# A change to a kernel

A Trainium2 kernel in raw Bass for eight cores. Each change is traced through the code before it is run; then its result is given, and at the end why.

## The inputs

From the reference program:

~~~python
D_MODEL = 1024
BATCH = 8
SEQ = 2048
DEPTH = 1
DEC_BATCH = 128
DEC_SEQ = 8
EPS = 1e-5
W_MIX = D_MODEL
W_CONV = W_MIX // 2
W_SSM = W_MIX - W_CONV
CONV_W = 3
SSM_H = 16
N_GROUPS = W_SSM // SSM_H
STATE_P = 64
D_FF = ((8 * D_MODEL // 3 + 255) // 256) * 256
def setup_inputs(seed: int = 0) -> dict:
    key = jax.random.key(seed)
    ks = jax.random.split(key, 26)
    nrm = jax.random.normal
    lam_im_base = math.pi * jnp.arange(STATE_P, dtype=jnp.float32)
    return {
        'x_prompt': nrm(ks[0], (BATCH, SEQ, D_MODEL), jnp.float32),
        'x_sample': nrm(ks[1], (DEC_BATCH, DEC_SEQ, D_MODEL), jnp.float32),
        'cache_conv': nrm(ks[2], (DEPTH, DEC_BATCH, CONV_W - 1, W_CONV), jnp.float32),
        'state_ssm_re': 0.5 * nrm(ks[3], (DEPTH, DEC_BATCH, N_GROUPS, STATE_P), jnp.float32),
        'state_ssm_im': 0.5 * nrm(ks[4], (DEPTH, DEC_BATCH, N_GROUPS, STATE_P), jnp.float32),
        'norm_mix': 1.0 + 0.02 * nrm(ks[5], (DEPTH, D_MODEL), jnp.float32),
        'w_in': nrm(ks[6], (DEPTH, D_MODEL, 3 * W_CONV + W_SSM), jnp.float32) * D_MODEL ** -0.5,
        'conv_w': nrm(ks[7], (DEPTH, CONV_W, W_CONV), jnp.float32) * CONV_W ** -0.5,
        'ssm_lam_re': -0.5 + 0.01 * nrm(ks[8], (DEPTH, N_GROUPS, STATE_P), jnp.float32),
        'ssm_lam_im': lam_im_base + 0.01 * nrm(ks[9], (DEPTH, N_GROUPS, STATE_P), jnp.float32),
        'ssm_log_dt': jax.random.uniform(ks[10], (DEPTH, N_GROUPS), jnp.float32,
                                         minval=math.log(1e-3), maxval=math.log(1e-1)),
        'ssm_b_re': nrm(ks[11], (DEPTH, N_GROUPS, STATE_P, SSM_H), jnp.float32) * (2 * SSM_H) ** -0.5,
        'ssm_b_im': nrm(ks[12], (DEPTH, N_GROUPS, STATE_P, SSM_H), jnp.float32) * (2 * SSM_H) ** -0.5,
        'ssm_c_re': nrm(ks[13], (DEPTH, N_GROUPS, SSM_H, STATE_P), jnp.float32) * STATE_P ** -0.5,
        'ssm_c_im': nrm(ks[14], (DEPTH, N_GROUPS, SSM_H, STATE_P), jnp.float32) * STATE_P ** -0.5,
        'ssm_d': nrm(ks[15], (DEPTH, W_SSM), jnp.float32),
        'w_glu': nrm(ks[16], (DEPTH, W_SSM, W_SSM), jnp.float32) * W_SSM ** -0.5,
        'b_glu': 0.01 * nrm(ks[17], (DEPTH, W_SSM), jnp.float32),
        'w_out': nrm(ks[18], (DEPTH, W_MIX, D_MODEL), jnp.float32) * W_MIX ** -0.5,
        'norm_ffn': 1.0 + 0.02 * nrm(ks[19], (DEPTH, D_MODEL), jnp.float32),
        'w_gate': nrm(ks[20], (DEPTH, D_MODEL, D_FF), jnp.float32) * D_MODEL ** -0.5,
        'w_up': nrm(ks[21], (DEPTH, D_MODEL, D_FF), jnp.float32) * D_MODEL ** -0.5,
        'w_down': nrm(ks[22], (DEPTH, D_FF, D_MODEL), jnp.float32) * D_FF ** -0.5,
        'norm_final': 1.0 + 0.02 * nrm(ks[23], (D_MODEL,), jnp.float32),
    }
~~~

## The kernel

This version passes the check below. Parts that the changes do not touch are left out, as marked.

~~~python
import math
from contextlib import ExitStack
from itertools import cycle
import numpy as np
import concourse.bass as bass
import concourse.mybir as mybir
from concourse.bass_utils import run_bass_kernel_spmd
F32 = mybir.dt.float32
BF16 = mybir.dt.bfloat16
AF = mybir.ActivationFunctionType
ALU = mybir.AluOpType
MUL, ADD, SUB = ALU.mult, ALU.add, ALU.subtract
NCORES = 8
D = 1024
DFF = 2816
NF = 22
EPS = 1e-5
NPOS = 2176
NTILE = 17
NC_ = 272
NCP = 256
INV2PI = 1.0 / (2.0 * math.pi)
TWO_PI = 6.2831845
MAGIC = 12582912.0
O_LR, O_LI, O_LD = 0, 16, 32
O_I9, O_DREP = 48, 64
NPT = 128
O_BR, O_BI, O_CR, O_CI = 128, 384, 640, 896
NPB = 1152
A_BG, A_CW, A_M, A_EPS, A_HPI, A_IOTA = 0, 4, 16, 18, 19, 20
NPA = 276
CH5 = [(lo, min(lo + 436, NPOS)) for lo in range(0, NPOS, 436)]
W_ORDER = [12, 13, 14, 15, 8, 4, 9, 5, 0, 10, 6, 1, 11, 7, 2, 3]
NWI = 6
SLOT = {m: n % NWI for n, m in enumerate(W_ORDER)}
class Sig:
    def __init__(self, sem, at, known):
        self.sem = sem
        self.at = at
        self.known = known
        self.n = 0
    def up(self, key, by=1):
        self.n += by
        self.at[key] = self.n
        return by
    def __call__(self, key):
        return self.sem, self.at[key] if self.known else 1
class Banks:
    def __init__(self):
        self.holder = [None] * 8
        self.of = {}
    def turn(self, b, key, sig, by):
        was = self.holder[b]
        self.holder[b] = (sig, by)
        self.of[key] = b
        return [] if was is None else [was[0](was[1])]
def build_nc():
    counts = {}
    program(counts, False)
    return program(counts, True)
def program(counts, known):
    nc = bass.Bass("TRN2", target_bir_lowering=False)
    dt_in = lambda n, s: nc.dram_tensor(n, s, F32, kind="ExternalInput").ap()
    dt_out = lambda n, s: nc.dram_tensor(n, s, F32, kind="ExternalOutput").ap()
# ... lines 65 to 69 left out
    g1_d = dt_in("g1", [D])
    g2_d = dt_in("g2", [D])
    g3_d = dt_in("g3", [D])
    win_d = dt_in("win", [16, 128, 1024])
# ... lines 74 to 81 left out
    x1_s = nc.dram_tensor("x1_s", [NPOS, D], F32, kind="Internal").ap()
    with ExitStack() as st, nc.allow_non_contiguous_dma(reason="small param layouts"):
        base = (nc.sbuf_base + 63) // 64 * 64
        room = nc.sbuf_usable_end - base - 64
        st.enter_context(nc.sbuf_tensor("slab", [128, room // 4], F32))
        T = lambda name, off, shape, dt=F32: nc.alloc_sbuf_tensor_at(name, list(shape), dt, offset=base + off)
        PSUM = st.enter_context(nc.psum_tensor("PSUM", [128, 8, 512], F32))
        def sig(name):
            return Sig(st.enter_context(nc.semaphore("s_" + name)), counts.setdefault(name, {}), known)
        XT = T("XT", 0, [128, 8, NPOS], BF16)
        MIX = [T("MIX%d" % k, 34816 + k * 4352, [128, NPOS], BF16) for k in range(8)]
        UB = [T("UB%d" % j, 69632 + j * 4352, [128, NPOS], BF16) for j in range(4)]
        BLT = T("BLT", 87040, [128, 4, 8, 2, 128], BF16)
        WOUT = [T("WOUT%d" % k, o, [128, D], BF16) for k, o in enumerate(
            (133888, 135936, 137984, 140032, 162560 + 4 * 2048, 162560 + 5 * 2048, 162560 + 2 * 2048, 112128))]
        VX = [T("VX%d" % i, 103424 + i * 10880, [128, 10, NC_]) for i in range(2)]
        XR = [T("XR%d" % i, o, [128, D]) for i, o in enumerate((
# ... lines 99 to 101 left out
        XN = [T("XN%d" % i, o, [128, D], BF16) for i, o in enumerate((119808, 121856, 158944, 192384))]
        ZR = [T("Z%d" % i, 125184 + i * 4352, [128, 2, 4, NC_], BF16) for i in range(2)]
        IDF = T("IDF", 123904, [128, 2, 128])
        G1B = T("G1B", 125184, [128, D])
        BDR = T("BDR", 67584, [128, 16, 32])
        NBDI = T("NBDI", 61472 + 2048, [128, 16, 32])
        COS = [T("COS%d" % i, 133888 + i * 8192, [128, 4, NCP]) for i in range(2)]
        SIN = [T("SIN%d" % i, 133888 + i * 8192 + 4096, [128, 4, NCP]) for i in range(2)]
# ... lines 110 to 112 left out
        PARP = T("PARP", 152320, [128, NPB - NPT])
        WIN = [T("WIN%d" % i, 162560 + i * 2048, [128, 8, 128], BF16) for i in range(NWI)]
        WGLU = T("WGLU", 162560, [128, 4, 512], BF16)
        KT = T("KT", 174848, [128, 4, 8, 128], BF16)
        CH = T("CH", 183040, [128, 16, 8, 2, 32], BF16)
        CA = [T("CA0", 60928, [128, 8, NC_])] * 3 + [T("CA3", 103424, [128, 8, NC_])]
        ZN = T("ZN", 150272 + 8192, [128, 2, 16, 16])
        GT = [T("GT%d" % i, 125184 + i * 1024, [128, 436], BF16) for i in range(4)]
        G2B = T("G2B", 69632, [128, D])
        JNK0 = T("JNK0", 67584, [128, D], BF16)
        PB = [T("PB%d" % i, o, [128, 8, 16, 16]) for i, o in enumerate((133888, 142080, 87040, 95232))]
        TB = [T("TB%d" % i, o, [128, 4112], BF16) for i, o in enumerate((53248, 183040))]
        CLR = T("CLR", 34816, [128, 16, 9, 16])
        CLI = T("CLI", 34816 + 9216, [128, 16, 9, 16])
        CLP = T("CLP", 143104, [128, 16, 9, 16])
        q_off = [61472]
        m_off = [199424]
        def qt(name, n=256):
            t = T(name, q_off[0], [128, n])
            q_off[0] += n * 4
            return t
        def mt(name, shape, dt=F32):
            n = 2 if dt == BF16 else 4
            for s in shape[1:]:
                n *= s
            t = T(name, m_off[0], shape, dt)
            m_off[0] = (m_off[0] + n + 31) // 32 * 32
            return t
        bbr, bbi, qb, qd = (qt(n) for n in ("bbr", "bbi", "qb", "qd"))
        PART = mt("PART", [128, NPT])
        PARA = mt("PARA", [128, NPA])
        H0 = mt("H0", [128, 2, 16, 16])
        XC = [mt("XC%d" % i, [128, 436]) for i in range(2)]
        CCH = mt("CCH", [128, 4, 2, 16])
        OSC = mt("OSC", [128, 4, 2, 17])
        IDB = mt("IDB", [128, 128], BF16)
        IDH = [T("IDH%d" % i, 65568 + 256 * i, [128, 128], BF16) for i in range(2)]
        SS = [mt("SS%d" % i, [128, NTILE]) for i in range(3)]
        RS = [mt("RS%d" % i, [128, NTILE]) for i in range(3)]
        L9R = mt("L9R", [128, 16, 9])
        L9I = mt("L9I", [128, 16, 9])
        RR = mt("RR", [128, 16])
        F8 = mt("F8", [128, 16])
        ZPO = mt("ZPO", [128, 2, 16])
# ... lines 157 to 159 left out
        ACT_ = [T("ACT%d" % f, 34816 + f * 4352, [128, NPOS], BF16) for f in range(NF)]
        WD = [T("WD%d" % f, 130560 + f * 2048, [128, D], BF16) for f in range(NF)]
        WGU = [T("WGU%d" % i, 175616 + i * 4096, [128, 2, 8, 128], BF16) for i in range(3)]
        SIL = [T("SIL%d" % i, 187904 + i * 1792, [128, 436]) for i in range(2)]
        G3B = T("G3B", 191488, [128, D])
        X1R = [T("X1R%d" % i, i * 4096, [128, D]) for i in range(4)]
        YO = [T("YO%d" % i, 16384 + i * 4096, [128, D]) for i in range(3)]
        JNK = T("JNK", 28672, [128, D], BF16)
        LDX = [sig("ldx%d" % i) for i in range(10)]
        LDX2 = [sig("ldx2_%d" % i) for i in range(8)]
        LDPT, LDPA, LDG1, LDPP, LDPC, LDH0, LDCC, LDG2, LDG3 = (
            sig(n) for n in ("ldpt", "ldpa", "ldg1", "ldpp", "ldpc", "ldh0", "ldcc", "ldg2", "ldg3"))
        LDW = [sig("ldw%d" % i) for i in range(NWI)]
        LDGLU, LDWO, LDWD = sig("ldglu"), sig("ldwo"), sig("ldwd")
        LDGU = [sig("ldgu%d" % i) for i in range(3)]
        STX = [sig("stx%d" % i) for i in range(8)]
        LDX1 = [sig("ldx1_%d" % i) for i in range(4)]
        STY = [sig("sty%d" % i) for i in range(3)]
        STO = sig("sto")
        TR, PJ, BTP, KTM, EP, ES, YP, GL, WO, GU, DN = (
            sig(n) for n in ("tr", "pj", "btp", "ktm", "ep", "es", "yp", "gl", "wo", "gu", "dn"))
        PA, SQ, RT, XTA, UBA, MKA, KTA, TBA, XCA, HAL, CAA, GEL, ZHA, SGA, SLA = (
            sig(n) for n in ("pa", "sq", "rt", "xta", "uba", "mka", "kta", "tba", "xca", "hal", "caa", "gel",
                             "zha", "sga", "sla"))
        PV, RCP, XNV, XTV, VXV, LV, TPV, MXV, ZNV, GTV, X1V, ACV, Y1V, YOV, KTV, TBV = (
            sig(n) for n in ("pv", "rcp", "xnv", "xtv", "vxv", "lv", "tpv", "mxv", "znv", "gtv", "x1v",
                             "acv", "y1v", "yov", "ktv", "tbv"))
        PP, CHP = (sig(n) for n in ("pp", "chp"))
        BK = Banks()
        pt_ = lambda o, n: PART[:, o:o + n]
        pp_ = lambda o, n: PARP[:, o - NPT:o - NPT + n]
        HPI = PARA[:, A_HPI:A_HPI + 1]
        IOTA = PARA[:, A_IOTA:A_IOTA + NCP]
        M_ = [PARA[:, A_M:A_M + 1], PARA[:, A_M + 1:A_M + 2]]
# ... lines 194 to 199 left out
        tbo = lambda r: TB[r][:, 16:].rearrange("p (m c) -> p m c", c=32)[:, :, 0:16]
        pbo = lambda n: PB[n][:, :, :, :].rearrange("p q a h -> p (q a) h")
        b8 = lambda t: w16(t).unsqueeze(1).to_broadcast([128, 8, 16, 16])
        b16 = lambda t: t[:, :].unsqueeze(2).to_broadcast([128, 16, 16])
        h16 = lambda o: pp_(o, 256).rearrange("p (a h) -> p a h", h=16)
        w16 = lambda t: t[:, :].rearrange("p (a h) -> p a h", h=16)
        c4 = lambda o: h16(o).unsqueeze(2).to_broadcast([128, 16, 9, 16])
        l4 = lambda t: t[:, :, :].unsqueeze(3).to_broadcast([128, 16, 9, 16])
        kv = lambda b: PSUM[:, b, :].rearrange("p (j s h) -> p j s h", j=4, s=8)
        idf, idg = IDF[:, 0, :], IDF[:, 1, :]
        caf = [t[:, :, :].rearrange("p s c -> p (s c)") for t in CA]
        flat = lambda v: v[:, :, :].rearrange("p s c -> p (s c)")
        xt_sig = lambda ci, t, hh: XTV if hh == 1 and (ci == 1 or t % 2) else XTA
        ub_sig = lambda j: UBA
        last_q = lambda t: min(q for q in range(5) if CH5[q][1] >= (t + 1) * 128)
        need_t = lambda q: (CH5[q][1] + 127) // 128
        def tensor(e):
            eight = cycle(range(8))
            four = cycle(range(4))
            def tr(ci, t):
                i = t % 4
                e.wait_ge(*XNV((ci, t)))
                if ci == 0 and t == 0:
                    e.wait_ge(*PP("idb"))
                for hh in range(2):
                    b = next(eight)
                    for w in BK.turn(b, ("tr", ci, t, hh), xt_sig(ci, t, hh), (ci, t, hh)):
                        e.wait_ge(*w)
                    for kk in range(4):
                        k = hh * 4 + kk
                        mm = e.matmul(PSUM[:, b, kk * 128:(kk + 1) * 128], lhsT=XN[i][:, k * 128:(k + 1) * 128],
                                      rhs=IDB[:, :], start=True, stop=True)
                    mm.then_inc(TR.sem, TR.up((ci, t, hh)))
            def xt_ready(ci, q):
                t = need_t(q) - 1
                e.wait_ge(*XTA((ci, t, 0)))
                e.wait_ge(*xt_sig(ci, t, 1)((ci, t, 1)))
                if t > 0:
                    e.wait_ge(*xt_sig(ci, t - 1, 1)((ci, t - 1, 1)))
            def proj(ring, m, q, by, key):
                lo, hi = CH5[q]
                i = SLOT[m]
                b = next(ring)
                if q == 0:
                    e.wait_ge(*LDW[i](m))
                for w in BK.turn(b, ("pj", m, q), by, key):
                    e.wait_ge(*w)
                for k in range(8):
                    mm = e.matmul(PSUM[:, b, 0:hi - lo], lhsT=WIN[i][:, k, :], rhs=XT[:, k, lo:hi],
                                  start=(k == 0), stop=(k == 7))
                mm.then_inc(PJ.sem, PJ.up((m, q)))
            def cx(j, q):
                proj(four, 8 + j, q, XCA, (j, q))
                proj(four, 4 + j, q, VXV, (j, q))
            def bm(j):
                e.wait_ge(*TPV((j, 0)))
                for q in range(5):
                    proj(four, j, q, MXV, (j, q))
            def e_prompt(j):
                e.wait_ge(*MKA((j, 3)))
                e.wait_ge(*ub_sig(j)((j, 4)))
                for k in range(4):
                    for w in BK.turn(4 + k, ("e", j, k), LV, ("s2", j, k // 2)):
                        e.wait_ge(*w)
                for ri in range(2):
                    for s in range(8):
                        for k in range(4):
                            mm = e.matmul(PSUM[:, 4 + k, ri * NCP:(ri + 1) * NCP],
                                          lhsT=BLT[32 * k:32 * k + 32, j, 7 - s, ri, :],
                                          rhs=UB[j][32 * k:32 * k + 32, s * NC_:s * NC_ + NCP],
                                          start=(s == 0), stop=(s == 7), tile_position=(32 * k, 0),
                                          skip_group_check=True)
                mm.then_inc(EP.sem, EP.up(j))
            def e_sample():
                for k in range(4):
                    for w in BK.turn(4 + k, ("es", k), ZNV, "last"):
                        e.wait_ge(*w)
                for j in range(4):
                    for ri in range(2):
                        col = (ri * 4 + j) * 16
                        for s in range(8):
                            for k in range(4):
                                mm = e.matmul(PSUM[:, 4 + k, col:col + 16],
                                              lhsT=BLT[32 * k:32 * k + 32, j, 7 - s, ri, :],
                                              rhs=UB[j][32 * k:32 * k + 32, s * NC_ + NCP:(s + 1) * NC_],
                                              start=(s == 0), stop=(s == 7), tile_position=(32 * k, 0),
                                              skip_group_check=True)
                mm.then_inc(ES.sem, ES.up("es"))
            def b_table(j, ring):
                e.wait_ge(*PV("tb1"))
# ... lines 290 to 301 left out
            def k_table():
                b = next(four)
                for w in BK.turn(b, "kt", KTA, "last"):
                    e.wait_ge(*w)
# ... lines 306 to 314 left out
                mm.then_inc(KTM.sem, KTM.up("kt"))
            def y_out(j, ring):
                z = ZR[j % 2]
                e.wait_ge(*LV(("p1", j, 1)))
                e.wait_ge(*ZHA(("h", j)))
                if j == 0:
                    e.wait_ge(*KTA("last"))
                    e.wait_ge(*CHP("last"))
                for s in range(8):
                    b = next(ring)
                    for w in BK.turn(b, ("y", j, s), GEL, (j, s)):
                        e.wait_ge(*w)
                    for tau in range(s + 1):
                        e.matmul(PSUM[:, b, 0:NC_], lhsT=KT[:, j, tau, :],
                                 rhs=UB[j][:, (s - tau) * NC_:(s - tau + 1) * NC_], start=(tau == 0), stop=False,
                                 skip_group_check=True)
                    for ri in range(2):
                        for k in range(4):
                            mm = e.matmul(PSUM[32 * k:32 * k + 32, b, 0:NC_], lhsT=CH[:, 4 * j + k, s, ri, :],
                                          rhs=z[:, ri, k, :], start=False, stop=(ri == 1),
                                          tile_position=(0, 32 * k), skip_group_check=True)
                    mm.then_inc(YP.sem, YP.up((j, s)))
            def glu(q):
                lo, hi = CH5[q]
                e.wait_ge(*GEL((3, (hi - 1) // NC_)))
                for m in range(4):
                    b = next(eight)
                    for w in BK.turn(b, ("gl", q, m), SGA, (q, m)):
                        e.wait_ge(*w)
                    for k in range(4):
                        mm = e.matmul(PSUM[:, b, 0:hi - lo], lhsT=WGLU[:, k, m * 128:(m + 1) * 128],
                                      rhs=MIX[4 + k][:, lo:hi], start=(k == 0), stop=(k == 3))
                    mm.then_inc(GL.sem, GL.up((q, m)))
            def w_out(t):
                e.wait_ge(*GTV((last_q(t), 3)))
                for half in range(2):
                    b = next(eight)
                    for w in BK.turn(b, ("wo", t, half), X1V, (t, half)):
                        e.wait_ge(*w)
                    for k in range(8):
                        mm = e.matmul(PSUM[:, b, :], lhsT=MIX[k][:, t * 128:(t + 1) * 128],
                                      rhs=WOUT[k][:, half * 512:(half + 1) * 512], start=(k == 0), stop=(k == 7))
                    mm.then_inc(WO.sem, WO.up((t, half)))
# ... lines 358 to 387 left out
                xt_ready(0, q)
                for j in range(4):
                    proj(eight, 12 + j, q, ub_sig(j), (j, q))
            b_table(0, eight)
            e_prompt(0)
            k_table()
            for q in range(5):
                cx(0, q)
                if q < 3:
                    b_table(q + 1, four)
            for i in range(4):
                if i:
                    bm(i - 1)
                    y_out(i - 1, four)
                if i < 3:
                    for q in range(4):
                        cx(i + 1, q)
                    e_prompt(i + 1)
                    cx(i + 1, 4)
            e_sample()
            y_out(3, four)
            bm(3)
            e.wait_ge(*LDGLU(3))
            for q in range(5):
                glu(q)
            e.wait_ge(*LDWO(6))
            for t in range(NTILE):
                w_out(t)
                if t >= 3:
                    tr(1, t - 3)
            tr(1, 14)
            gate_up(0, 0)
            tr(1, 15)
            gate_up(0, 1)
            tr(1, 16)
            for q in range(2, 5):
                gate_up(0, q)
            for f in range(1, NF):
                for q in range(5):
                    gate_up(f, q)
            for t in range(NTILE):
                down(t)
        def scalar(e):
            def sq(ci, t, x, junk):
                e.activation(out=junk, in_=x, func=AF.Square, accum_out=SS[ci][:, t:t + 1]).then_inc(
                    SQ.sem, SQ.up((ci, t)))
            def rt(ci, t, n):
                e.wait_ge(*SQ((ci, t + n - 1)))
                e.activation(out=RS[ci][:, t:t + n], in_=SS[ci][:, t:t + n], func=AF.Sqrt, scale=1.0 / D,
                             bias=PARA[:, A_EPS:A_EPS + 1]).then_inc(RT.sem, RT.up((ci, t)))
            def sq0(t):
                e.wait_ge(*LDX[t % 10](("x", t)))
                if t:
                    e.wait_ge(*SQ((0, t - 1)))
                sq(0, t, XR[t % 10][:, :], JNK0[:, :])
            def xt(ci, t, hh):
                b = BK.of["tr", ci, t, hh]
                e.wait_ge(*TR((ci, t, hh)))
                e.copy(out=XT[:, hh * 4:hh * 4 + 4, t * 128:(t + 1) * 128],
                       in_=PSUM[:, b, :].rearrange("p (k c) -> p k c", k=4)).then_inc(XTA.sem, XTA.up((ci, t, hh)))
            def xts(ci, t):
                for hh in range(2):
                    if xt_sig(ci, t, hh) is XTA:
                        xt(ci, t, hh)
            def ub(j, q):
                lo, hi = CH5[q]
                b = BK.of["pj", 12 + j, q]
                e.wait_ge(*PJ((12 + j, q)))
                e.copy(out=UB[j][:, lo:hi], in_=PSUM[:, b, 0:hi - lo]).then_inc(UBA.sem, UBA.up((j, q)))
            def ubs(q):
                for j in range(4):
                    ub(j, q)
            def mask(j, g):
                b = BK.of["bt", j, g]
                e.wait_ge(*BTP((j, g)))
                if (j, g) == (0, 0):
                    e.wait_ge(*PV("tb1"))
                e.copy(out=BLT[:, j, 2 * g:2 * g + 2, :, :].rearrange("p q r s -> p (q r s)"),
                       in_=PSUM[:, b, :]).then_inc(MKA.sem, MKA.up((j, g)))
            def masks(j):
                for g in range(4):
                    mask(j, g)
            def angles(j):
                if j < 2:
                    e.wait_ge(*PV("cli" if j else "tb0"))
                if j >= 2:
                    e.wait_ge(*LV(("sm", j - 2, 1)))
                for k in range(4):
                    pr = 4 * j + k
                    e.activation(out=SIN[j % 2][:, k, :], in_=IOTA, func=AF.Copy, scale=F8[:, pr:pr + 1]).then_inc(
                        TBA.sem, TBA.up(("a", j, k)))
            def sines(j):
                c, s = t3(COS[j % 2]), t3(SIN[j % 2])
                e.wait_ge(*TBV(("t", j)))
                e.activation(out=c, in_=s, func=AF.Abs).then_inc(TBA.sem, TBA.up(("abs", j)))
                e.wait_ge(*TBA(("abs", j)))
                e.activation(out=c, in_=c, func=AF.Sin, scale=-TWO_PI, bias=HPI).then_inc(TBA.sem, TBA.up(("cos", j)))
                e.activation(out=s, in_=s, func=AF.Sin, scale=TWO_PI).then_inc(TBA.sem, TBA.up(("sin", j)))
            def xc(j, q):
                lo, hi = CH5[q]
                b = BK.of["pj", 8 + j, q]
                e.wait_ge(*PJ((8 + j, q)))
                if (j, q) > (0, 1):
                    e.wait_ge(*VXV((j, q - 2) if q >= 2 else (j - 1, q + 3)))
                e.copy(out=XC[(5 * j + q) % 2][:, 0:hi - lo], in_=PSUM[:, b, 0:hi - lo]).then_inc(
                    XCA.sem, XCA.up((j, q)))
            def halo(j):
                v = VX[j % 2]
                e.wait_ge(*VXV((j, 4)))
                e.copy(out=v[:, 0:2, 1:NCP], in_=v[:, 8:10, 0:NCP - 1]).then_inc(HAL.sem, HAL.up(("h", j)))
                e.mul(out=v[:, 0:2, 0:1], in_=PARA[:, 0:2].unsqueeze(2), mul=0.0).then_inc(HAL.sem, HAL.up(("z", j)))
                e.copy(out=v[:, 0:2, NCP:NC_], in_=CCH[:, j, :, :]).then_inc(HAL.sem, HAL.up(("c", j)))
                e.copy(out=OSC[:, j, :, :], in_=v[:, 8:10, NCP - 1:NC_]).then_inc(HAL.sem, HAL.up(("o", j)))
            def tap(j):
                if j == 0:
                    e.wait_ge(*BTP((3, 3)))
                    e.wait_ge(*KTM("kt"))
                elif j < 3:
                    e.wait_ge(*MXV((j - 1, 4)))
                else:
                    e.wait_ge(*TPV((2, 0)))
                    e.wait_ge(*HAL(("o", 2)))
                e.activation(out=caf[j], in_=flat(VX[j % 2])[:, 2 * NC_:], func=AF.Copy,
                             scale=PARA[:, A_CW + 3 * j + 2:A_CW + 3 * j + 3]).then_inc(CAA.sem, CAA.up(j))
            def z_const(i):
                e.mul(out=ZR[i][:, :, :, 0:1], in_=PARA[:, 0:8].rearrange("p (a b c) -> p a b c", a=2, b=4),
                      mul=0.0).then_inc(ZHA.sem, ZHA.up(("c", i)))
            def z_h0(j):
                if j >= 2:
                    e.wait_ge(*YP((j - 2, 7)))
                e.copy(out=ZR[j % 2][:, :, :, NCP:NC_], in_=H0[:, :, 4 * j:4 * j + 4, :]).then_inc(
                    ZHA.sem, ZHA.up(("h", j)))
            def gelu(j):
                if j == 2:
                    e.wait_ge(*MXV((2, 4)))
                for s in range(8):
                    b = BK.of["y", j, s]
                    e.wait_ge(*YP((j, s)))
                    e.activation(out=MIX[4 + j][:, s * NC_:(s + 1) * NC_], in_=PSUM[:, b, 0:NC_],
                                 func=AF.Gelu_apprx_tanh).then_inc(GEL.sem, GEL.up((j, s)))
# ... lines 528 to 627 left out
                    xc(i + 1, 0)
                    xc(i + 1, 1)
                    if i:
                        z_h0(i + 1)
                    sines(i + 1)
                    xc(i + 1, 2)
                    xc(i + 1, 3)
            gelu(3)
            for q in range(5):
                lo, hi = CH5[q]
                for m in range(4):
                    b = BK.of["gl", q, m]
                    e.wait_ge(*GL((q, m)))
                    if q:
                        e.wait_ge(*GTV((q - 1, m)))
                    e.activation(out=GT[m][:, 0:hi - lo], in_=PSUM[:, b, 0:hi - lo], func=AF.Sigmoid,
                                 bias=PARA[:, A_BG + m:A_BG + m + 1]).then_inc(SGA.sem, SGA.up((q, m)))
            for t in range(NTILE):
                e.wait_ge(*X1V((t, 1)))
                if t >= 4:
                    e.wait_ge(*TR((1, t - 4, 1)))
                sq(1, t, X2[t % 8][:, :], XN[t % 4][:, :])
                rt(1, t, 1)
                if t >= 3:
                    xts(1, t - 3)
            def silu(f, q):
                lo, hi = CH5[q]
                n = 5 * f + q
                b = BK.of["gu", f, q, 0]
                e.wait_ge(*GU((f, q, 0)))
                if n >= 2:
                    e.wait_ge(*ACV(((n - 2) // 5, (n - 2) % 5)))
                e.activation(out=SIL[n % 2][:, 0:hi - lo], in_=PSUM[:, b, 0:hi - lo], func=AF.Silu).then_inc(
                    SLA.sem, SLA.up((f, q)))
            xts(1, 14)
            for q in range(5):
                silu(0, q)
                if q < 2:
                    xts(1, 15 + q)
# ... lines 667 to 673 left out
        def vector(e):
            def tt(o, a, b, op, key, *after):
                for k in after:
                    e.wait_ge(*PV(k))
                e.tensor_tensor(out=o, in0=a, in1=b, op=op).then_inc(PV.sem, PV.up(key))
            def rnd(o, a, key, *after):
                for k in after:
                    e.wait_ge(*PV(k))
                e.tensor_scalar(out=o, in0=a, scalar1=MAGIC, scalar2=MAGIC, op0=ADD, op1=SUB).then_inc(
                    PV.sem, PV.up(key))
            def less1(o, a, key, *after):
                for k in after:
                    e.wait_ge(*PV(k))
                e.tensor_scalar(out=o, in0=a, scalar1=-1.0, scalar2=None, op0=ADD).then_inc(PV.sem, PV.up(key))
            def quot0(p, lr, li, s0, s1):
                tt(s0, lr, lr, MUL, p + "s0")
                tt(s1, li, li, MUL, p + "s1")
                tt(s0, s0, s1, ADD, p + "s", p + "s1")
                e.wait_ge(*PV(p + "s"))
                e.reciprocal(out=s0, in_=s0).then_inc(PV.sem, PV.up(p + "r"))
            def quot1(p, nr, Li, lr, li, o_r, o_i, s0, s1, *after):
                tt(o_r, nr, lr, MUL, p + "a", p + "r", *after)
                tt(s1, Li, li, MUL, p + "b")
                tt(o_i, Li, lr, MUL, p + "e")
                tt(o_r, o_r, s1, ADD, p + "c", p + "b")
                tt(s1, nr, li, MUL, p + "f", p + "c")
                tt(o_r, o_r, s0, MUL, p + "qr", p + "c")
                tt(o_i, o_i, s1, SUB, p + "g", p + "f")
                tt(o_i, o_i, s0, MUL, p + "qi", p + "g")
            def rcp(ci, t, n):
                e.wait_ge(*RT((ci, t)))
                e.reciprocal(out=RS[ci][:, t:t + n], in_=RS[ci][:, t:t + n]).then_inc(RCP.sem, RCP.up((ci, t)))
            def xn0(t, n=2):
                rcp(0, t, n)
                e.wait_ge(*RCP((0, t)))
                for u in range(t, t + n):
                    if u == 0:
                        e.wait_ge(*LDG1(0))
                    if u >= 4:
                        e.wait_ge(*TR((0, u - 4, 1)))
                    e.scalar_tensor_tensor(out=XN[u % 4][:, :], in0=XR[u % 10][:, :], scalar=RS[0][:, u:u + 1],
                                           in1=G1B[:, :], op0=MUL, op1=MUL).then_inc(XNV.sem, XNV.up((0, u)))
            def xn1(t):
                rcp(1, t, 1)
                e.wait_ge(*RCP((1, t)))
                e.scalar_tensor_tensor(out=XN[t % 4][:, :], in0=X2[t % 8][:, :], scalar=RS[1][:, t:t + 1],
                                       in1=G2B[:, :], op0=MUL, op1=MUL).then_inc(XNV.sem, XNV.up((1, t)))
            def xt(ci, t):
                if xt_sig(ci, t, 1) is XTA:
                    return
                b = BK.of["tr", ci, t, 1]
                e.wait_ge(*TR((ci, t, 1)))
                e.tensor_copy(out=XT[:, 4:8, t * 128:(t + 1) * 128],
                              in_=PSUM[:, b, :].rearrange("p (k c) -> p k c", k=4)).then_inc(
                    XTV.sem, XTV.up((ci, t, 1)))
            def turn(j):
                e.wait_ge(*TBA(("a", j, 3)))
                e.tensor_scalar(out=t3(COS[j % 2]), in0=t3(SIN[j % 2]), scalar1=MAGIC, scalar2=MAGIC, op0=ADD,
                                op1=SUB).then_inc(TBV.sem, TBV.up(("r", j)))
            def unturn(j):
                e.wait_ge(*TBV(("r", j)))
                e.tensor_tensor(out=t3(SIN[j % 2]), in0=t3(SIN[j % 2]), in1=t3(COS[j % 2]), op=SUB).then_inc(
                    TBV.sem, TBV.up(("t", j)))
            def vx(j, q):
                lo, hi = CH5[q]
                b = BK.of["pj", 4 + j, q]
                e.wait_ge(*PJ((4 + j, q)))
                e.wait_ge(*XCA((j, q)))
                if j == 1 and q == 0:
                    e.wait_ge(*TR((0, 16, 1)))
                if j >= 2 and q == 0:
                    e.wait_ge(*HAL(("o", j - 2)))
                e.tensor_tensor(out=flat(VX[j % 2])[:, 2 * NC_ + lo:2 * NC_ + hi], in0=PSUM[:, b, 0:hi - lo],
                                in1=XC[(5 * j + q) % 2][:, 0:hi - lo], op=MUL).then_inc(VXV.sem, VXV.up((j, q)))
            def mix(j, q):
                lo, hi = CH5[q]
                b = BK.of["pj", j, q]
                if (j, q) == (0, 0):
                    e.wait_ge(*CHP("last"))
                e.wait_ge(*PJ((j, q)))
                e.tensor_tensor(out=MIX[j][:, lo:hi], in0=PSUM[:, b, 0:hi - lo], in1=caf[j][:, lo:hi],
                                op=MUL).then_inc(MXV.sem, MXV.up((j, q)))
            def taps(j, k):
                vf = flat(VX[j % 2])
                if k == 1:
                    e.wait_ge(*HAL(("c", j)))
                    e.wait_ge(*CAA(j))
                else:
                    e.wait_ge(*TPV((j, 1)))
                e.scalar_tensor_tensor(out=caf[j], in0=vf[:, k * NC_:k * NC_ + 8 * NC_],
                                       scalar=PARA[:, A_CW + 3 * j + k:A_CW + 3 * j + k + 1], in1=caf[j], op0=MUL,
                                       op1=ADD).then_inc(TPV.sem, TPV.up((j, k)))
            def scan_part(j, hk, part):
                c, s, z = COS[j % 2], SIN[j % 2], ZR[j % 2]
                ks = slice(2 * hk, 2 * hk + 2)
                cb = c[:, ks, :].unsqueeze(1).to_broadcast([128, 2, 2, NCP])
                sn = s[:, ks, :].unsqueeze(1).to_broadcast([128, 2, 2, NCP])
                ev = PSUM[:, 4 + 2 * hk:6 + 2 * hk, :].rearrange("p k (r c) -> p r k c", r=2)
                if part == 0:
# ... lines 773 to 787 left out
                if part == 2:
                    e.wait_ge(*LV(("b", j, hk)))
                    for ri in range(2):
                        for kk in range(2):
                            pr = 4 * j + 2 * hk + kk
                            e.tensor_tensor_scan(out=S1[:, ri, kk, :], data0=RR[:, pr:pr + 1].to_broadcast([128, NCP]),
                                                 data1=S3[:, ri, kk, :], initial=0.0, op0=MUL, op1=ADD).then_inc(
                                LV.sem, LV.up(("sc" if ri + kk == 2 else (ri, kk), j, hk)))
                if part == 3:
                    e.wait_ge(*LV(("sc", j, hk)))
                    e.tensor_tensor(out=f4(S2), in0=f4(S1), in1=cb, op=MUL).then_inc(LV.sem, LV.up(("cm", j, hk)))
                    e.tensor_tensor(out=f4(S3), in0=f4(S1), in1=sn, op=MUL).then_inc(LV.sem, LV.up(("sm", j, hk)))
                if part == 4:
# ... lines 801 to 806 left out
                    two = (((S2, 0), (S3, 1), SUB), ((S3, 0), (S2, 1), ADD))
                    for ri, (a, b, op) in enumerate(two):
                        e.tensor_tensor(out=z[:, ri, ks, 1:NCP], in0=a[0][:, a[1], :, 0:NCP - 1],
                                        in1=b[0][:, b[1], :, 0:NCP - 1], op=op).then_inc(
                            LV.sem, LV.up(("z%d" % ri, j, hk)))
                        e.tensor_tensor(out=ZPO[:, ri, 4 * j + 2 * hk:4 * j + 2 * hk + 2],
                                        in0=a[0][:, a[1], :, NCP - 1], in1=b[0][:, b[1], :, NCP - 1],
                                        op=op).then_inc(LV.sem, LV.up(("p%d" % ri, j, hk)))
            def first_half(i):
                scan_part(i, 0, 0)
                vx(i, 4)
                mix(i - 1, 0)
                mix(i - 1, 1)
                scan_part(i, 0, 1)
                mix(i - 1, 2)
                scan_part(i, 0, 2)
                mix(i - 1, 3)
                mix(i - 1, 4)
                scan_part(i, 0, 3)
                if i < 3:
# ... lines 827 to 830 left out
            def act(f, q):
                lo, hi = CH5[q]
                b = BK.of["gu", f, q, 1]
                if f == 12 and q == 0:
                    for u in range(10, 16):
                        e.wait_ge(*STX[u % 8](u))
                e.wait_ge(*GU((f, q, 1)))
                e.wait_ge(*SLA((f, q)))
                e.tensor_tensor(out=ACT_[f][:, lo:hi], in0=PSUM[:, b, 0:hi - lo],
                                in1=SIL[(5 * f + q) % 2][:, 0:hi - lo], op=MUL).then_inc(ACV.sem, ACV.up((f, q)))
# ... lines 841 to 917 left out
            vx(0, 4)
            for i in range(4):
                if i:
                    first_half(i)
                scan_part(i, 1, 0)
                scan_part(i, 1, 1)
                if i < 3:
                    vx(i + 1, 0)
                scan_part(i, 1, 2)
                if i < 3:
                    vx(i + 1, 1)
                scan_part(i, 1, 3)
                if i < 3:
                    taps(i, 1)
                    vx(i + 1, 2)
                scan_part(i, 1, 4)
                if i < 3:
                    taps(i, 0)
                    vx(i + 1, 3)
            es = PSUM[:, 4:8, 0:128].rearrange("p k (r j b) -> p r j k b", r=2, j=4)
            z4 = lambda ri: ZN[:, ri, :, :].rearrange("p (j k) b -> p j k b", j=4)
            l8 = lambda t: t[:, :, 8].unsqueeze(2).to_broadcast([128, 16, 16])
            s_a = S1[:, 0, 0, :].rearrange("p (a b) -> p a b", a=16)
            s_b = S1[:, 0, 1, :].rearrange("p (a b) -> p a b", a=16)
            e.wait_ge(*LV(("p1", 3, 1)))
            e.wait_ge(*ES("es"))
            for ri, (c0, c1, op) in enumerate(((L9R, L9I, SUB), (L9I, L9R, ADD))):
                if ri:
                    e.wait_ge(*ZNV(("s", 0)))
                e.tensor_tensor(out=s_a, in0=H0[:, 0, :, :], in1=l8(c0), op=MUL).then_inc(ZNV.sem, ZNV.up(("a", ri)))
                e.tensor_tensor(out=s_b, in0=H0[:, 1, :, :], in1=l8(c1), op=MUL).then_inc(ZNV.sem, ZNV.up(("b", ri)))
                e.wait_ge(*ZNV(("b", ri)))
                e.tensor_tensor(out=ZN[:, ri, :, :], in0=s_a, in1=s_b, op=op).then_inc(ZNV.sem, ZNV.up(("s", ri)))
                e.wait_ge(*ZNV(("s", ri)))
                for j in range(4):
                    e.tensor_tensor(out=z4(ri)[:, j], in0=z4(ri)[:, j], in1=es[:, ri, j], op=ADD).then_inc(
                        ZNV.sem, ZNV.up("last" if (ri, j) == (1, 3) else (ri, j)))
            taps(3, 1)
            taps(3, 0)
            for q in range(5):
                mix(3, q)
            for q in range(5):
                lo, hi = CH5[q]
                e.wait_ge(*GL((q, 3)))
                for m in range(4):
                    e.wait_ge(*SGA((q, m)))
                    e.tensor_tensor(out=MIX[4 + m][:, lo:hi], in0=MIX[4 + m][:, lo:hi], in1=GT[m][:, 0:hi - lo],
                                    op=MUL).then_inc(GTV.sem, GTV.up((q, m)))
            e.wait_ge(*LDG2(0))
            for t in range(NTILE):
                x = X2[t % 8]
                e.wait_ge(*LDX2[t % 8](t))
                for half in range(2):
                    b = BK.of["wo", t, half]
                    xs = x[:, half * 512:(half + 1) * 512]
                    e.wait_ge(*WO((t, half)))
                    e.tensor_tensor(out=xs, in0=PSUM[:, b, :], in1=xs, op=ADD).then_inc(X1V.sem, X1V.up((t, half)))
                if t:
                    xn1(t - 1)
                if t >= 3:
# ... lines 978 to 1002 left out
        def gpsimd(e):
            def load_win(n):
                i, m = n % NWI, W_ORDER[n]
                if n >= NWI:
                    e.wait_ge(*PJ((W_ORDER[n - NWI], 4)))
                e.dma_start(out=WIN[i][:, :, :].rearrange("p k c -> p (k c)"), in_=win_d[m]).then_inc(
                    LDW[i].sem, LDW[i].up(m, 16))
            def load_gu(f):
                if f >= 3:
                    e.wait_ge(*GU((f - 3, 4, 1)))
                e.dma_start(out=WGU[f % 3][:, :, :, :].rearrange("p a k c -> p (a k c)"), in_=wgu_d[f]).then_inc(
                    LDGU[f % 3].sem, LDGU[f % 3].up(f, 16))
            def load_wd(f):
                e.dma_start(out=WD[f][:, :], in_=wd_d[f]).then_inc(LDWD.sem, LDWD.up(f, 16))
            def load_wout(k):
                e.dma_start(out=WOUT[k][:, :], in_=wout_d[k]).then_inc(LDWO.sem, LDWO.up(k, 16))
# ... lines 1019 to 1070 left out
            for i in range(4):
# ... lines 1072 to 1080 left out
                if i == 2:
# ... lines 1082 to 1088 left out
                    e.wait_ge(*HAL(("o", 2)))
                    e.wait_ge(*TPV((2, 0)))
                    load_wout(7)
            e.wait_ge(*YP((3, 7)))
# ... lines 1093 to 1096 left out
            load_gu(2)
            e.wait_ge(*STO(0))
            e.wait_ge(*TR((1, 14, 1)))
            e.wait_ge(*XNV((1, 16)))
# ... lines 1101 to 1107 left out
        def sync(e):
            def load_x(t):
                if t >= 10:
                    e.wait_ge(*XNV((0, t - 10)))
                e.dma_start(out=XR[t % 10][:, :], in_=x_d[t * 128:(t + 1) * 128, :]).then_inc(
                    LDX[t % 10].sem, LDX[t % 10].up(("x", t), 16))
            def load_x2(t):
                e.dma_start(out=X2[t % 8][:, :], in_=x_d[t * 128:(t + 1) * 128, :]).then_inc(
                    LDX2[t % 8].sem, LDX2[t % 8].up(t, 16))
            def load_x1(t):
                e.dma_start(out=X1R[t % 4][:, :], in_=x1_s[t * 128:(t + 1) * 128, :]).then_inc(
                    LDX1[t % 4].sem, LDX1[t % 4].up(t, 16))
            load_x(0)
            load_x(1)
            e.dma_start(out=G1B[:, :], in_=g1_d.partition_broadcast(128)).then_inc(LDG1.sem, LDG1.up(0, 16))
            load_x(2)
            load_x(3)
            e.dma_start(out=PARP[:, 0:512], in_=parb_d[:, NPT:O_CR]).then_inc(LDPP.sem, LDPP.up(0, 16))
            for t in range(4, NTILE):
                load_x(t)
            e.dma_start(out=PARP[:, 512:1024], in_=parb_d[:, O_CR:NPB]).then_inc(LDPC.sem, LDPC.up(0, 16))
            e.dma_start(out=H0[:, :, :, :].rearrange("p a b c -> p (a b c)"), in_=h0_d).then_inc(
                LDH0.sem, LDH0.up(0, 16))
            e.dma_start(out=CCH[:, :, :, :].rearrange("p a b c -> p (a b c)"), in_=cch_d).then_inc(
                LDCC.sem, LDCC.up(0, 16))
            e.wait_ge(*LV(("sm", 3, 1)))
            load_x2(0)
            load_x2(1)
            e.wait_ge(*MXV((3, 4)))
            e.wait_ge(*HAL(("o", 3)))
            e.dma_start(out=conv_o, in_=OSC[:, :, :, :].rearrange("p a b c -> p (a b c)")).then_inc(
                STO.sem, STO.up(1, 16))
            e.wait_ge(*LV(("p1", 3, 1)))
            e.dma_start(out=zp_o, in_=ZPO[:, :, :].rearrange("p a b -> p (a b)")).then_inc(STO.sem, STO.up(2, 16))
            e.wait_ge(*ZNV("last"))
            e.dma_start(out=zn_o, in_=ZN[:, :, :, :].rearrange("p a b c -> p (a b c)")).then_inc(
                STO.sem, STO.up(0, 16))
            e.dma_start(out=G2B[:, :], in_=g2_d.partition_broadcast(128)).then_inc(LDG2.sem, LDG2.up(0, 16))
            for t in range(2, 8):
                load_x2(t)
            for t in range(NTILE):
                e.wait_ge(*X1V((t, 1)))
                e.dma_start(out=x1_s[t * 128:(t + 1) * 128, :], in_=X2[t % 8][:, :]).then_inc(
                    STX[t % 8].sem, STX[t % 8].up(t, 16))
                if t >= 2 and t + 6 < NTILE:
                    e.wait_ge(*STX[(t - 2) % 8](t - 2))
                    e.wait_ge(*XNV((1, t - 2)))
                    load_x2(t + 6)
            e.wait_ge(*TR((1, 15, 1)))
            e.dma_start(out=G3B[:, :], in_=g3_d.partition_broadcast(128)).then_inc(LDG3.sem, LDG3.up(0, 16))
            for t in range(9, NTILE):
                e.wait_ge(*STX[t % 8](t))
            e.wait_ge(*GU((NF - 1, 4, 1)))
            for t in range(3):
                load_x1(t)
            for t in range(NTILE):
                if t + 3 < NTILE:
                    if t:
                        e.wait_ge(*YOV(t - 1))
# ... lines 1167 to 1170 left out
            for t in range(NTILE - 3, NTILE):
                e.wait_ge(*STY[t % 3](t))
            e.wait_ge(*STO(0))
        with nc.Block() as block:
            block.tensor(tensor)
# ... lines 1176 to 1180 left out
_NC_CACHE = {}
def kernel(x_prompt, x_sample, cache_conv, state_ssm_re, state_ssm_im,
# ... lines 1183 to 1189 left out
    def pl(a):
        a = f(a).reshape((16, 2, 64) + np.shape(a)[3:])
        a = np.moveaxis(a, 0, 2)
        return a.reshape(128, -1)
# ... lines 1194 to 1200 left out
    parb = np.concatenate([
        pl(ssm_lam_re), pl(ssm_lam_im), ld_p, np.tile(np.arange(16, dtype=np.float32), (128, 1)),
# ... lines 1203 to 1256 left out
~~~

## The check

Each version is built for the chip and then run in the instruction-level simulator with its race detector on. The run must end, and the outputs must be finite and agree with the reference within bounds. A version can fail by a data race, a semaphore race, a deadlock, NaN or inf, wrong values, a read of memory that it has not written, or a refusal by the build. The simulator fills memory that was never written with NaN and refuses most reads of bytes that still belong to an earlier tile.

## Change 1, to the kernel above

~~~diff
--- before.py
+++ after.py
@@ -216,6 +216,7 @@
         def tensor(e):
             eight = cycle(range(8))
             four = cycle(range(4))
+            upper = cycle(range(4, 8))
             def tr(ci, t):
                 i = t % 4
                 e.wait_ge(*XNV((ci, t)))
@@ -251,9 +252,10 @@
             def cx(j, q):
                 proj(four, 8 + j, q, XCA, (j, q))
                 proj(four, 4 + j, q, VXV, (j, q))
-            def bm(j):
-                e.wait_ge(*TPV((j, 0)))
-                for q in range(5):
+            def bm(j, qs=range(5)):
+                if j < 3:
+                    e.wait_ge(*TPV((j, 0)))
+                for q in qs:
                     proj(four, j, q, MXV, (j, q))
             def e_prompt(j):
                 e.wait_ge(*MKA((j, 3)))
@@ -404,9 +406,10 @@
                         cx(i + 1, q)
                     e_prompt(i + 1)
                     cx(i + 1, 4)
+            bm(3, range(4))
+            y_out(3, upper)
+            bm(3, (4,))
             e_sample()
-            y_out(3, four)
-            bm(3)
             e.wait_ge(*LDGLU(3))
             for q in range(5):
                 glu(q)
@@ -934,6 +937,10 @@
                 if i < 3:
                     taps(i, 0)
                     vx(i + 1, 3)
+            taps(3, 1)
+            taps(3, 0)
+            for q in range(5):
+                mix(3, q)
             es = PSUM[:, 4:8, 0:128].rearrange("p k (r j b) -> p r j k b", r=2, j=4)
             z4 = lambda ri: ZN[:, ri, :, :].rearrange("p (j k) b -> p j k b", j=4)
             l8 = lambda t: t[:, :, 8].unsqueeze(2).to_broadcast([128, 16, 16])
@@ -952,10 +959,6 @@
                 for j in range(4):
                     e.tensor_tensor(out=z4(ri)[:, j], in0=z4(ri)[:, j], in1=es[:, ri, j], op=ADD).then_inc(
                         ZNV.sem, ZNV.up("last" if (ri, j) == (1, 3) else (ri, j)))
-            taps(3, 1)
-            taps(3, 0)
-            for q in range(5):
-                mix(3, q)
             for q in range(5):
                 lo, hi = CH5[q]
                 e.wait_ge(*GL((q, 3)))
@@ -1133,8 +1136,14 @@
             e.wait_ge(*LV(("sm", 3, 1)))
             load_x2(0)
             load_x2(1)
+            e.wait_ge(*ES("es"))
+            e.dma_start(out=G2B[:, :], in_=g2_d.partition_broadcast(128)).then_inc(LDG2.sem, LDG2.up(0, 16))
+            for t in range(2, 6):
+                load_x2(t)
             e.wait_ge(*MXV((3, 4)))
             e.wait_ge(*HAL(("o", 3)))
+            load_x2(6)
+            load_x2(7)
             e.dma_start(out=conv_o, in_=OSC[:, :, :, :].rearrange("p a b c -> p (a b c)")).then_inc(
                 STO.sem, STO.up(1, 16))
             e.wait_ge(*LV(("p1", 3, 1)))
@@ -1142,9 +1151,6 @@
             e.wait_ge(*ZNV("last"))
             e.dma_start(out=zn_o, in_=ZN[:, :, :, :].rearrange("p a b c -> p (a b c)")).then_inc(
                 STO.sem, STO.up(0, 16))
-            e.dma_start(out=G2B[:, :], in_=g2_d.partition_broadcast(128)).then_inc(LDG2.sem, LDG2.up(0, 16))
-            for t in range(2, 8):
-                load_x2(t)
             for t in range(NTILE):
                 e.wait_ge(*X1V((t, 1)))
                 e.dma_start(out=x1_s[t * 128:(t + 1) * 128, :], in_=X2[t % 8][:, :]).then_inc(
~~~

### Trace

1. Hunks in order.
   - Tensor gains a ring `upper` over banks 4 to 7.
   - `bm` gains `qs`, and waits on `TPV((j, 0))` only for `j < 3`.
   - The tail becomes `bm(3, range(4))`, `y_out(3, upper)`, `bm(3, (4,))`, `e_sample()`. It was `e_sample`, `y_out(3, four)`, `bm(3)`.
   - Vector: `taps(3, 1)`, `taps(3, 0)` and the five `mix(3, q)` move ahead of the ZN block. They touch CA3, VX1 and MIX3.
   - Sync: `G2B` and X2 loads 2 to 5 move behind `ES("es")`. Loads 6 and 7 come after `MXV((3, 4))` and `HAL(("o", 3))`.

2. Ring `upper`. Does `y_out(3, upper)` take banks still in use? For s = 0..3 it takes banks 4, 5, 6, 7, and `BK.turn` returns the holder's wait. `e_prompt(3)` left ("e", 3, k) there with `LV(("s2", 3, k // 2))`. `y_out` also waits on `LV(("p1", 3, 1))`, which is later on Vector. For s = 4..7 the same banks return with `GEL((3, 0))` to `GEL((3, 3))`. Then `e_sample` turns banks 4 to 7 with holders `GEL((3, 4))` to `GEL((3, 7))`, so gelu's reads are over before the sample matmuls write. Each group in a bank has been evacuated before the next one's `start=True`, so the bit clearing harms no open sum. This place closes.

3. Banks of `bm(3)`. The ring `four` was last used by `y_out(2, four)`: eight turns, so each of banks 0 to 3 is held by one of y(2, 4..7), with `GEL((2, s))` as the wait. The four chunks q = 0..3 take those four banks. Chunk q = 4 returns to the bank of q = 0, held with `MXV((3, 0))`. Its wait is therefore on Vector's first `mix(3, 0)`.

4. Can that circle? PE issues the q = 0..3 products without needing any `mix(3)`. Vector reaches `taps(3, 1)` after `scan_part(3, 1, 4)`, and waits on `HAL(("c", 3))` and `CAA(3)`. `tap(3)` on Scalar waits on `TPV((2, 0))` and `HAL(("o", 2))`, both raised before; its place in Scalar's order is left out, but `gelu(3)` is directly followed by the sigmoid loop, so the call lies before `gelu(3)`. `mix(3, 0)` then needs `PJ((3, 0))`, issued before `y_out(3)`. `mix(3, 4)` needs `PJ((3, 4))`, issued after `y_out(3)`, which needs only gelu(3) on Scalar. Vector's wait on `ES("es")` now comes after `mix(3, 4)`, and PE reaches `e_sample` without needing the ZN block. No cycle appears in the printed lines.

5. The dropped wait in `bm`. What did `TPV((3, 0))` protect? PE reads WIN and XT, neither written by the taps, so PE itself does not need it. The consumer is Vector:
   `e.wait_ge(*PJ((j, q)))` and then `in1=caf[j][:, lo:hi]`.
   `caf[j]` is written by `taps(j, 0)`: `out=caf[j] ... .then_inc(TPV.sem, TPV.up((j, k)))`. With the old `bm`, PE waited for `TPV((j, 0))` before the projection, so `PJ((j, 0))` reaching its value meant that the tap result had landed. For j = 0, 1, 2 that chain stands.

6. The same chain for j = 3. Vector issues `taps(3, 1)`, then `taps(3, 0)` behind `TPV((3, 1))`, then `mix(3, 0)` directly. The only wait between `taps(3, 0)` and `mix(3, 0)` is `PJ((3, 0))`, since the `CHP` wait in `mix` applies to (0, 0) alone. Does `PJ((3, 0))` now imply `TPV((3, 0))`? The PE waits ahead of it are `LDW` for m = 3, the `GEL((2, s))` turn of step 3, and everything earlier in PE order: `MXV((2, ...))`, `LV`, `XCA`, `VXV` for j up to 3, and TPV up to (2, 0). Each concerns work before `taps(3, 0)` on Vector or independent of it. PE can finish `PJ((3, 0))` while Vector is still in its scan, so the wait is met without TPV.

7. Does issue on one engine close it? `taps(3, 0)` writes all 2176 fp32 columns of CA3, and `mix(3, 0)` reads columns 0 to 435, `mix(3, 1)` 436 to 871, up to `mix(3, 4)` 1744 to 2175. The Trainium skill's VectorE page says that the pipeline flush after an op does not make a same-engine read-after-write safe: with no semaphore, the next op can read stale data. The kernel's own lines act on this: `taps(3, 0)` waits on `TPV((3, 1))` for the same buffer, and `unturn` waits on `TBV(("r", j))`. So `mix(3, 0)` reads bytes written by an instruction whose completion nothing orders before it. The later chunks have no TPV wait either, and `PJ((3, 1))` to `PJ((3, 3))` give none. `PJ((3, 4))` follows the `MXV((3, 0))` turn, which does not close the first pair.

8. A last route: could `MXV`, `HAL` or `CAA` order it? `CAA(3)` precedes `taps(3, 1)`, and no engine waits on `TPV((3, 0))` in the printed lines between the two instructions. The pair is unordered on every schedule.

9. Sync loads. `G2B` covers 69632 to 73728, inside UB0 (69632 to 73984). UB0's readers are `y_out` and the e matmuls; `ES` is raised by the last sample matmul, and matmuls complete in program order, so every read is over. X2's offsets lie in lines 99 to 101, left out, so loads 2 to 5 cannot be judged. `STO(0)` is still the third increment on that semaphore.

10. The ZN block moved later on Vector keeps its `LV(("p1", 3, 1))` and `ES` waits, and `glu`'s turn of banks 4 to 7 waits on `ZNV("last")`. `glu` reads MIX4 to 7 behind `GEL`, and banks 0 to 3 turn on `MXV((3, q))`. That place closes.

11. Weighing: the deadlock question closes, the bank questions close, and one pair stays open. `mix(3, 0)` reads CA3 right behind `taps(3, 0)` with no wait on `TPV((3, 0))`, because the wait that carried that order went with `if j < 3`. A race detector that follows semaphores should report it as a data race on CA3, whatever the schedule. Stale values could be the symptom on a chip. The forecast is a data race.

Verdict before the run: it fails with a data race (chance of passing: 7 in 100).

### Result

The version failed with a data race.

~~~text
RaceCondition: Single-core race (core 0)
READ(CA3_113) without proper synchronization with prior op WRITE(CA3_113) which is DVE instruction #240, but this READ is only synchronized with DVE instructions through #239.
Prior Instruction I-7183 : DVE TensorScalarPtr out=[dt.float32@CA3_113_set:[[2176, 128], [1, 2176]]] in=[dt.float32@VX1_66_set:[[2720, 128], [1, 2176]], dt.float32@PARA_135_set+13:[[276, 128], [1, 1]], dt.float32@CA3_113_set:[[2176, 128], [1, 2176]]] op0=AluOpType.mult reverse0=False op1=AluOpType.add reverse1=False apply_transpose=False is_tensor_scalar_addr=False is_scalar_tensor_tensor=True is_tensor_tensor_scan=False negate_second_output=False  update:S[s_tpv]++1
Current Instruction I-7185 : DVE TensorTensor out=[dt.bfloat16@MIX3_47_set:[[2176, 128], [1, 436]]] in=[dt.float32@PSUM_set:[[4096, 128], [1, 436]], dt.float32@CA3_113_set:[[2176, 128], [1, 436]]] op=AluOpType.mult  update:S[s_mxv]++1
~~~

## Trying a fix

Steps 5 to 8 found it: the READ of CA3_113 is mix(3, 0), needing DVE #240, taps(3, 0), but ordered only through #239. Vector must wait itself. Likewise, early X2 loads no longer order zn_o's ZN read before sq(1, 2) writes XN2, which overlaps it; STO(0) must.

~~~diff
--- before.py
+++ after.py
@@ -650,4 +650,6 @@
                 if t >= 4:
                     e.wait_ge(*TR((1, t - 4, 1)))
+                if t == 2:
+                    e.wait_ge(*STO(0))
                 sq(1, t, X2[t % 8][:, :], XN[t % 4][:, :])
                 rt(1, t, 1)
@@ -940,4 +942,5 @@
             taps(3, 1)
             taps(3, 0)
+            e.wait_ge(*TPV((3, 0)))
             for q in range(5):
                 mix(3, q)
~~~

The Vector wait covers all five mix(3, q) reads and leaves the new PE order alone. STO(0) is the third of three increments, so its full count covers the ZN store before XN2 is overwritten; sync issues that store without needing the second normalisation, so no cycle appears. The left-out X2 offsets remain the risk: loads 2 to 5 may touch scratch that the ZN block still reads. Passing is likely. Chance of passing: 83 in 100.

The patched version passed the check.

The run confirms that both added waits pass together; it tests neither alone, and the patched version was not run on a chip. The Vector wait cures the CA3 fault and keeps the new PE order. The `STO(0)` wait gives up the overlap of `sq(1, 2)` with the three stores on that semaphore, though only the ZN store needs it. The first wait could also stand in `mix`, under `(j, q) == (3, 0)`. Vector is not the only engine that could carry it: PE's old `TPV((3, 0))` wait in `bm` would order the pair too, but it would again hold `bm(3)` and the later PE work behind the taps.

## Why change 1 failed

On Vector a same-engine read needs a wait or an explicit drain behind the write: the race message shows that order missing, and the Trainium skill's VectorE page warns of stale data with no semaphore. Before the change, PE's `TPV((3, 0))` wait carried that order through `PJ((3, 0))`. The page's measured stale bytes are the writer's tail, or a [P,1] scalar; the mix reads the head of a long write, so harm on a chip is unclear.

For ZN, the old order came through the DMA rings: within one ring, a later packet's write comes after an earlier packet's read. X2 load 2 was issued behind the `zn_o` store, and `sq(1, 2)` waits on `X1V((2, 1))`, whose add on Vector had waited for that load's full count. Issued ahead of the store, the load says nothing about the store's read.

The trace in hindsight. Steps 5 to 7 decided it: the dropped `TPV` wait, the `PJ` that no longer implies it, and no closure by issue order.

Step 2 is false in "Each group in a bank has been evacuated before the next one's `start=True`": `e_sample` runs eight groups in each of its banks, one after another, and none is evacuated between them. Each is complete before the next one starts, and they use separate columns, so no open sum is harmed and the step's conclusion stands.

Step 4 is false in "which needs only gelu(3) on Scalar": `y_out` also waits on `LV(("p1", j, 1))` and `ZHA(("h", j))`. Both come without `mix(3)`, as far as printed: `scan_part(3, 1, 4)` precedes the taps, and `z_h0(3)` waits on `YP((1, 7))`. So its no-cycle result stands on the printed lines.

Step 11 is false in "one pair stays open", and step 10 closes the ZN block without looking at ZN's store. ZN (158464 to 160512) shares bytes with XN2 (158944 to 160992), which `sq(1, 2)` writes as its junk output. With change 1, no printed line holds `sq(1, 2)` until the `zn_o` store has read ZN. The patched version adds the wait on `STO(0)` at t == 2; no run reported this second pair, and none tested its wait alone.

Step 4's place for `tap(3)` was inferred, since the line that calls it is left out, and step 9 left the X2 offsets open. The patched version passed with the early loads in place and met no deadlock, but those lines remain unseen.

To carry over. When a wait is removed from a producing engine because its own operands do not need it, check whether a consumer's wait on that producer was also carrying the order of some other write and read, on the consumer's own engine included, as `PJ((3, 0))` carried `TPV((3, 0))` for CA3.
